# Input RMSNorm moved ahead of the projection: x loaded per row block, scaled in SBUF before the transposes, output scaling removed, start-up order of the engines rearranged

A Trainium2 kernel in raw Bass, reviewed for correctness before it was run.

## The reference

~~~python
import math
import jax
import jax.numpy as jnp
from jax import lax
import numpy as np
D_MODEL = 2048
BATCH = 1
SEQ = 256
DEPTH = 1
CHUNK = 64
NORM_EPS = 1e-6
RWKV_HEAD_DIM = 64
RWKV_HEADS = D_MODEL // RWKV_HEAD_DIM
RWKV_DECAY_LORA = 96
RWKV_AAA_LORA = 96
RWKV_GATE_LORA = 256
RWKV_GN_EPS = 64e-5
GDN_HEAD_DIM = 128
GDN_HEADS = D_MODEL // GDN_HEAD_DIM
GDN_CONV = 4
D_FF = -(-8 * D_MODEL // (3 * 256)) * 256
RWKV_SPLITS = (D_MODEL, D_MODEL, D_MODEL, RWKV_DECAY_LORA, RWKV_AAA_LORA, RWKV_GATE_LORA)
RWKV_COLS = sum(RWKV_SPLITS)
IN_SPLITS = (RWKV_COLS, 3 * D_MODEL, D_MODEL, GDN_HEADS, GDN_HEADS, D_MODEL, D_MODEL)
IN_COLS = sum(IN_SPLITS)
kernel_name = 'hybrid_rwkv7_gdn_sandwich_block'
def _split(t, sizes):
    return jnp.split(t, [int(s) for s in np.cumsum(sizes)[:-1]], axis=-1)
def rmsnorm(x, w, eps=NORM_EPS):
    xf = x.astype(jnp.float32)
    y = xf * lax.rsqrt(jnp.mean(xf * xf, axis=-1, keepdims=True) + eps)
    return (y * w.astype(jnp.float32)).astype(x.dtype)
def l2norm(x, eps=1e-6):
    xf = x.astype(jnp.float32)
    return xf * lax.rsqrt(jnp.sum(xf * xf, axis=-1, keepdims=True) + eps)
def token_shift(x):
    return jnp.pad(x, ((0, 0), (1, 0), (0, 0)))[:, :-1]
def causal_depthwise_conv(x, w):
    k_width, chans = w.shape
    return lax.conv_general_dilated(
        x, w[:, None, :].astype(x.dtype), window_strides=(1,),
        padding=[(k_width - 1, 0)], dimension_numbers=('NWC', 'WIO', 'NWC'),
        feature_group_count=chans)
def rwkv7_recurrence(r, w, k, v, a, b):
    bsz, _, heads, n = r.shape
    def step(state, inp):
        r_t, w_t, k_t, v_t, a_t, b_t = inp
        sa = jnp.einsum('bhvk,bhk->bhv', state, a_t)
        state = (state * w_t[:, :, None, :] + sa[..., None] * b_t[:, :, None, :]
                 + v_t[..., None] * k_t[:, :, None, :])
        return state, jnp.einsum('bhvk,bhk->bhv', state, r_t)
    xs = tuple(jnp.moveaxis(t, 1, 0) for t in (r, w, k, v, a, b))
    s0 = jnp.zeros((bsz, heads, n, n), jnp.float32)
    _, y = lax.scan(step, s0, xs)
    return jnp.moveaxis(y, 0, 1)
def gated_delta_rule_chunked(q, k, v, g, beta):
    bsz, seq, heads, dk = q.shape
    dv = v.shape[-1]
    n_chunks = seq // CHUNK
    def blocks(t):
        t = t.reshape((bsz, n_chunks, CHUNK, heads) + t.shape[3:])
        return jnp.moveaxis(t, 3, 1)
    q, k, v, g, beta = blocks(q), blocks(k), blocks(v), blocks(g), blocks(beta)
    gc = jnp.cumsum(g, axis=-1)
    causal = jnp.tril(jnp.ones((CHUNK, CHUNK), bool))
    strict = jnp.tril(jnp.ones((CHUNK, CHUNK), bool), -1)
    decay = jnp.exp(jnp.where(causal, gc[..., :, None] - gc[..., None, :], -jnp.inf))
    kb = k * beta[..., None]
    vb = v * beta[..., None]
    lower = jnp.where(strict, jnp.einsum('bhncd,bhnsd->bhncs', kb, k) * decay, 0.0)
    eye = jnp.eye(CHUNK, dtype=q.dtype)
    tmat = lax.linalg.triangular_solve(eye + lower, jnp.broadcast_to(eye, lower.shape),
                                       left_side=True, lower=True)
    u = tmat @ vb
    wk = tmat @ (kb * jnp.exp(gc)[..., None])
    qk = jnp.einsum('bhncd,bhnsd->bhncs', q, k) * decay
    q_dec = q * jnp.exp(gc)[..., None]
    k_dec = k * jnp.exp(gc[..., -1:] - gc)[..., None]
    g_last = jnp.exp(gc[..., -1])
    def step(state, inp):
        u_i, w_i, qk_i, qd_i, kd_i, gl_i = inp
        v_new = u_i - w_i @ state
        o_i = qd_i @ state + qk_i @ v_new
        state = state * gl_i[..., None, None] + jnp.swapaxes(kd_i, -1, -2) @ v_new
        return state, o_i
    xs = tuple(jnp.moveaxis(t, 2, 0) for t in (u, wk, qk, q_dec, k_dec, g_last))
    s0 = jnp.zeros((bsz, heads, dk, dv), jnp.float32)
    _, o = lax.scan(step, s0, xs)
    o = jnp.moveaxis(o, 0, 2)
    return jnp.moveaxis(o, 1, 3).reshape(bsz, seq, heads, dv)
def hybrid_layer(x, norm_mix_pre, norm_mix_post, norm_ffn_pre, norm_ffn_post, w_in,
                 rwkv_mix, rwkv_w0, rwkv_w2, rwkv_a0, rwkv_a2, rwkv_g2, rwkv_k_k, rwkv_k_a,
                 rwkv_r_k, rwkv_ln_w, rwkv_ln_b, gdn_conv_w, gdn_a_log, gdn_dt_bias,
                 gdn_norm_w, w_out, ffn_w_gate, ffn_w_up, ffn_w_down):
    bsz, seq, d = x.shape
    f32 = jnp.float32
    rwkv_heads = lambda t: t.reshape(bsz, seq, RWKV_HEADS, RWKV_HEAD_DIM)
    gdn_heads = lambda t: t.reshape(bsz, seq, GDN_HEADS, GDN_HEAD_DIM)
    xn = rmsnorm(x, norm_mix_pre)
    p = (xn @ w_in).astype(f32)
    p_rwkv, p_qkv, p_z, p_beta, p_alpha, p_gate_a, p_gate_b = _split(p, IN_SPLITS)
    p_rwkv = p_rwkv + (token_shift(p_rwkv) - p_rwkv) * rwkv_mix.astype(f32)
    r, k, v, lw, la, lg = _split(p_rwkv, RWKV_SPLITS)
    w_log = -jax.nn.softplus(-(rwkv_w0.astype(f32) + jnp.tanh(lw) @ rwkv_w2.astype(f32))) - 0.5
    decay = jnp.exp(-jnp.exp(w_log))
    a = jax.nn.sigmoid(rwkv_a0.astype(f32) + la @ rwkv_a2.astype(f32))
    out_gate = jax.nn.sigmoid(lg) @ rwkv_g2.astype(f32)
    kk = l2norm(rwkv_heads(k * rwkv_k_k.astype(f32)))
    k = k * (1.0 + (a - 1.0) * rwkv_k_a.astype(f32))
    rh, kh, vh, ah = rwkv_heads(r), rwkv_heads(k), rwkv_heads(v), rwkv_heads(a)
    y = rwkv7_recurrence(rh, rwkv_heads(decay), kh, vh, -kk, kk * ah)
    mu = jnp.mean(y, axis=-1, keepdims=True)
    var = jnp.mean(jnp.square(y - mu), axis=-1, keepdims=True)
    y = ((y - mu) * lax.rsqrt(var + RWKV_GN_EPS)).reshape(bsz, seq, d) * rwkv_ln_w.astype(f32) + rwkv_ln_b.astype(f32)
    bonus = jnp.sum(rh * kh * rwkv_r_k.astype(f32), axis=-1, keepdims=True) * vh
    y_a = (y + bonus.reshape(bsz, seq, d)) * out_gate
    qkv = jax.nn.silu(causal_depthwise_conv(p_qkv, gdn_conv_w.astype(f32)))
    q, k, v = _split(qkv, (d, d, d))
    q = l2norm(gdn_heads(q)) * GDN_HEAD_DIM ** -0.5
    k = l2norm(gdn_heads(k))
    beta = jax.nn.sigmoid(p_beta)
    g = -jnp.exp(gdn_a_log.astype(f32)) * jax.nn.softplus(p_alpha + gdn_dt_bias.astype(f32))
    o = gated_delta_rule_chunked(q, k, gdn_heads(v), g, beta)
    o = rmsnorm(o, gdn_norm_w) * jax.nn.silu(gdn_heads(p_z))
    y_b = o.reshape(bsz, seq, d)
    mixed = jax.nn.sigmoid(p_gate_a) * y_a + jax.nn.sigmoid(p_gate_b) * y_b
    x = x + rmsnorm(mixed.astype(x.dtype) @ w_out, norm_mix_post)
    xn = rmsnorm(x, norm_ffn_pre)
    hidden = jax.nn.silu(xn @ ffn_w_gate) * (xn @ ffn_w_up)
    return x + rmsnorm(hidden @ ffn_w_down, norm_ffn_post)
def setup_inputs(seed: int = 0) -> dict:
    key = jax.random.key(seed)
    ks = jax.random.split(key, 26)
    L, D = DEPTH, D_MODEL
    nrm = lambda kk, shape, s: s * jax.random.normal(kk, shape, jnp.float32)
    gain = lambda kk, shape: 1.0 + nrm(kk, shape, 0.05)
    dt = jnp.exp(jax.random.uniform(ks[21], (L, GDN_HEADS), jnp.float32, math.log(1e-3), math.log(1e-1)))
    return {
        'x': nrm(ks[0], (BATCH, SEQ, D), 1.0),
        'norm_mix_pre': gain(ks[1], (L, D)),
        'norm_mix_post': gain(ks[2], (L, D)),
        'norm_ffn_pre': gain(ks[3], (L, D)),
        'norm_ffn_post': gain(ks[4], (L, D)),
        'w_in': nrm(ks[5], (L, D, IN_COLS), D ** -0.5),
        'rwkv_mix': jax.random.uniform(ks[6], (L, RWKV_COLS), jnp.float32),
        'rwkv_w0': jnp.linspace(-5.0, 1.0, D, dtype=jnp.float32)[None, :] + nrm(ks[7], (L, D), 0.1),
        'rwkv_w2': nrm(ks[8], (L, RWKV_DECAY_LORA, D), 0.1 * RWKV_DECAY_LORA ** -0.5),
        'rwkv_a0': nrm(ks[9], (L, D), 0.1),
        'rwkv_a2': nrm(ks[10], (L, RWKV_AAA_LORA, D), 0.1 * RWKV_AAA_LORA ** -0.5),
        'rwkv_g2': nrm(ks[11], (L, RWKV_GATE_LORA, D), RWKV_GATE_LORA ** -0.5),
        'rwkv_k_k': 0.85 + nrm(ks[12], (L, D), 0.05),
        'rwkv_k_a': gain(ks[13], (L, D)),
        'rwkv_r_k': nrm(ks[14], (L, RWKV_HEADS, RWKV_HEAD_DIM), 0.1),
        'rwkv_ln_w': gain(ks[15], (L, D)),
        'rwkv_ln_b': nrm(ks[16], (L, D), 0.02),
        'gdn_conv_w': nrm(ks[17], (L, GDN_CONV, 3 * D), GDN_CONV ** -0.5),
        'gdn_a_log': jnp.log(jax.random.uniform(ks[18], (L, GDN_HEADS), jnp.float32, 1.0, 16.0)),
        'gdn_dt_bias': dt + jnp.log(-jnp.expm1(-dt)),
        'gdn_norm_w': gain(ks[19], (L, GDN_HEAD_DIM)),
        'w_out': nrm(ks[20], (L, D, D), D ** -0.5),
        'ffn_w_gate': nrm(ks[22], (L, D, D_FF), D ** -0.5),
        'ffn_w_up': nrm(ks[23], (L, D, D_FF), D ** -0.5),
        'ffn_w_down': nrm(ks[24], (L, D_FF, D), D_FF ** -0.5),
    }
def reference(x, norm_mix_pre, norm_mix_post, norm_ffn_pre, norm_ffn_post, w_in,
              rwkv_mix, rwkv_w0, rwkv_w2, rwkv_a0, rwkv_a2, rwkv_g2, rwkv_k_k, rwkv_k_a,
              rwkv_r_k, rwkv_ln_w, rwkv_ln_b, gdn_conv_w, gdn_a_log, gdn_dt_bias,
              gdn_norm_w, w_out, ffn_w_gate, ffn_w_up, ffn_w_down):
    h = x
    for l in range(DEPTH):
        h = hybrid_layer(h, norm_mix_pre[l], norm_mix_post[l], norm_ffn_pre[l], norm_ffn_post[l],
                         w_in[l], rwkv_mix[l], rwkv_w0[l], rwkv_w2[l], rwkv_a0[l], rwkv_a2[l],
                         rwkv_g2[l], rwkv_k_k[l], rwkv_k_a[l], rwkv_r_k[l], rwkv_ln_w[l],
                         rwkv_ln_b[l], gdn_conv_w[l], gdn_a_log[l], gdn_dt_bias[l],
                         gdn_norm_w[l], w_out[l], ffn_w_gate[l], ffn_w_up[l], ffn_w_down[l])
    return h
_drawn_inputs = setup_inputs
def setup_inputs(seed=0):
    import zlib
    import numpy as np
    out = dict(_drawn_inputs(seed))
    spreads = {}
    factors = {'rwkv_w2': 8.0, 'rwkv_k_k': 4.411, 'rwkv_ln_b': 5.102}
    for name, (base, spread) in spreads.items():
        noise = np.random.default_rng([zlib.crc32(name.encode()), seed]).standard_normal(out[name].shape)
        drawn = base * np.exp(spread * noise) if base else spread * noise
        out[name] = jnp.asarray(drawn.astype(out[name].dtype))
    for name, factor in factors.items():
        out[name] = (out[name] * factor).astype(out[name].dtype)
    return out
~~~

## The kernel before

This version passed the check below.

Parts that the change does not touch are left out, as marked.

~~~python
from contextlib import ExitStack
import math
import numpy as np
import concourse.bass as bass
from concourse import mybir
F32 = mybir.dt.float32
F32R = mybir.dt.float32r
I32 = mybir.dt.int32
ALU = mybir.AluOpType
ACT = mybir.ActivationFunctionType
AX = mybir.AxisListType
P = 128
D = 2048
T = 256
NT = T // P
KC = D // P
NU = D // P
CH = 64
RH = 64
BK = 32
FF = 5632
FB = FF // 512
FKC = FF // P
LORA_W, LORA_A, LORA_G = 96, 96, 256
COL_LORA = 3 * D
COL_QKV = 3 * D + LORA_W + LORA_A + LORA_G
COL_Z = COL_QKV + 3 * D
COL_BETA = COL_Z + D
COL_GATE = COL_BETA + 32
NORM_EPS = 1e-6
GN_EPS = 64e-5
KAPPA = math.exp(-0.5)
PW = 384
QU = 24
QL = 16
LW = 480
QBUF = 4
LEAD = 2
FIRST = 18
(MIX_R, MIX_K, MIX_V, W0, A0, K_K, K_A, R_K) = range(8)
TAP = (8, 11, 16, 19)
NORM1, NORM2 = 14, 15
OMM, OKA, HW0, HA0 = 22, 25, 26, 27
NPAR = 28
class Steps:
    def __init__(self, sem, names):
        self.sem, self.names, self.n, self.next = sem, list(names), len(names), 0
# ... lines 48 to 54 left out
    def step(self, name, ins):
        ins.then_inc(self.sem, self.at(name))
def rsqrt_names(tag):
    return [f"{tag}{i}" for i in range(11)]
def rsqrt(nc, dve, done, tag, unit, y, v, t, lag=0):
    names = iter(rsqrt_names(tag))
    def step(ins):
        name = next(names)
        done.step(name, ins)
        dve.wait_ge(done.sem, done.after(name, unit, lag))
    step(nc.vector.tensor_scalar(y.bitcast(I32), v.bitcast(I32), -0.5, 1597463007.0, ALU.mult, ALU.add))
    step(nc.vector.tensor_scalar(v, v, -0.5, None, ALU.mult))
    for _ in range(3):
        step(nc.vector.tensor_tensor(t, y, y, ALU.mult))
        step(nc.vector.tensor_tensor(t, t, v, ALU.mult))
        step(nc.vector.scalar_tensor_tensor(y, t, 1.5, y, ALU.add, ALU.mult))
def build(nc, a, out):
    with ExitStack() as ctx:
        def sb(name, shape, dt=F32, c=ctx):
            return c.enter_context(nc.sbuf_tensor(name, shape, dt))
        def sem(name):
            return ctx.enter_context(nc.semaphore(name))
        ps = ctx.enter_context(nc.psum_tensor("ps", [P, 8, 512], F32))
        xh = sb("xh", [P, KC, T], F32R)
        xl = sb("xl", [P, KC, T], F32R)
        ident = sb("ident", [P, P])
        par = sb("par", [P, NPAR, NU])
        par2 = par[:].rearrange("p a b -> p (a b)")
        rx = sb("rx", [P, NT])
        keep = sb("keep", [P, KC, T])
        mixT = keep
        weights_in = [sem(f"weights_in{i}") for i in range(3)]
        small_in = sem("small_in")
        rows_in = sem("rows_in")
        tiles = sem("tiles")
        x_in = [sem(f"x_in{i}") for i in range(2)]
        masks_made = sem("masks_made")
        hi_ready, lo_ready = sem("hi_ready"), sem("lo_ready")
        quantum_done, pass_out = sem("quantum_done"), sem("pass_out")
        front_sem = [sem(f"{e}_front") for e in ("pe", "act", "dve", "pool")]
        back_sem = [sem(f"{e}_back") for e in ("pe", "act", "dve", "pool")]
        lora_in, gate_in, lnw_in, lnb_in = sem("lora_in"), sem("gate_in"), sem("lnw_in"), sem("lnb_in")
        w_in3 = a["w_in"][0].rearrange("(kc p) n -> p kc n", p=P)
        mix_ctx = ctx.enter_context(ExitStack())
        def mb(name, shape, dt=F32):
            return sb(name, shape, dt, mix_ctx)
        raw = [mb(f"raw{i}", [P, 8, PW]) for i in range(3)]
        pu = mb("pu", [P, NT, 3 * PW])
        hi = [mb(f"hi{i}", [P, 2, PW], F32R) for i in range(QBUF)]
        lo = [mb(f"lo{i}", [P, 2, PW], F32R) for i in range(QBUF)]
        tlw = mb("tlw", [LORA_W, T])
        tla = mb("tla", [LORA_A, T])
# ... lines 107 to 123 left out
        def columns(j, u):
# ... lines 125 to 128 left out
            return [COL_Z + u * P, COL_GATE + u * P, COL_GATE + D + u * P]
        def load_unit_weights(sp, u):
            for i in range(6):
                j, half = i // 2, i % 2
                fill = 4 + i
                sp.wait_ge(lo_ready, 24 * u + (4 * fill - 8))
                for seg, col in enumerate(columns(j, u)):
                    sp.dma_start(raw[fill % 3][:, :, seg * P:(seg + 1) * P],
                                 w_in3[:, 8 * half:8 * half + 8, bass.ds(col, P)]
                                 ).then_inc(weights_in[fill % 3], 16)
        def count(u, q):
            return q if u is None else QU * u + (QL + q)
        def raw_quantum(u, q):
            if u is None:
                return raw[(q // 4) % 3][:].rearrange("p a b -> p (a b)")[:, LW * (q % 4):LW * (q % 4) + LW]
            return raw[(q // 4 + 1) % 3][:, 2 * (q % 4):2 * (q % 4) + 2, :]
        def split_of(tiles_, u, q):
            if u is None:
                return tiles_[q % QBUF][:].rearrange("p a b -> p (a b)")[:, 0:LW]
            return tiles_[q % QBUF][:]
        def split_hi(act, u, q):
            fill = q // 4 + (0 if u is None else 4)
            arrived = 48 * (fill // 3 + 1)
            act.wait_ge(weights_in[fill % 3], arrived if u is None else 96 * u + arrived)
            if not (u is None and q < QBUF):
                act.wait_ge(quantum_done, count(u, q + 1 - QBUF))
            nc.scalar.activation(split_of(hi, u, q), raw_quantum(u, q), ACT.Copy).then_inc(hi_ready, 1)
        def split_lo(dve, u, q):
            dve.wait_ge(hi_ready, count(u, q + 1))
            nc.vector.tensor_tensor(split_of(lo, u, q), raw_quantum(u, q),
                                    split_of(hi, u, q).bitcast(F32), ALU.subtract).then_inc(lo_ready, 1)
        def product(o, kc, t, high, low):
            xs = slice(t * P, (t + 1) * P)
            nc.tensor.matmul(o, xh[:, kc, xs], high, start=kc == 0, stop=False)
            nc.tensor.matmul(o, xh[:, kc, xs], low, start=False, stop=False)
            return nc.tensor.matmul(o, xl[:, kc, xs], high, start=False, stop=kc == KC - 1)
        def project(pe, u, q):
            j = q // 8
            if q % 8 == 0 and not (isinstance(u, int) and u + j == 0):
                pe.wait_ge(pass_out, 3 * u + (2 + j))
            pe.wait_ge(lo_ready, count(u, q + 1))
            for k in range(2):
                for t in range(NT):
                    last = product(ps[:, 6 + t, 0:PW], 2 * (q % 8) + k, t, hi[q % QBUF][:, k, :], lo[q % QBUF][:, k, :])
            last.then_inc(quantum_done, 1)
        def project_lora(pe, q):
            pe.wait_ge(lo_ready, count(None, q + 1))
            for t in range(NT):
                last = product(ps[:, 4 + t, 0:LW], q, t, split_of(hi, None, q), split_of(lo, None, q))
            last.then_inc(quantum_done, 1)
        def take_out(act, u, j):
            act.wait_ge(quantum_done, count(u, 8 * (j + 1)))
            for t in range(NT):
                last = nc.scalar.activation(pu[:, t, (j % 3) * PW:(j % 3 + 1) * PW], ps[:, 6 + t, 0:PW], ACT.Copy,
                                            scale=rx[:, t:t + 1])
            last.then_inc(pass_out, 1)
        def pass_columns(u, j):
            return 3 * u + (3 + j)
        G8 = range(KC // 2)
        pre_dve = Steps(sem("pre_dve"), ["par"] + [f"lo{g}" for g in G8] + ["var"] + rsqrt_names("rs")
                        + ["omm", "oka", "hw0", "ha0", "lomm0", "lomm1", "lomm2", "lomm3", "gnw"]
                        + ["shift0", "shift1", "shift2", "shift3", "tlg", "beta", "y", "ymax", "yabs", "sp", "g"])
        pre_act = Steps(sem("pre_act"), [f"hi{g}" for g in G8] + ["ss0", "ss1"]
                        + ["un0", "un1", "un2", "un3", "tlw", "tla", "tlg", "beta", "alog", "exp", "ln"])
        pre_pe = Steps(sem("pre_pe"), ["par"] + [f"x{g}" for g in G8] + ["lora"])
        def transpose_x_pe(pe, done, src, read_out, groups=G8):
            for g in groups:
                if g >= 4:
                    pe.wait_ge(read_out.sem, read_out.after(f"lo{g - 4}"))
                for k in range(2):
                    for t in range(NT):
                        last = nc.tensor.transpose(ps[:, g % 4, k * T + t * P:k * T + (t + 1) * P],
                                                   src[:, t, (2 * g + k) * P:(2 * g + k + 1) * P], ident[:])
                done.step(f"x{g}", last)
        def transpose_x_act(act, done, turned, weight, groups=G8):
            for g in groups:
                act.wait_ge(turned.sem, turned.after(f"x{g}"))
                for k in range(2):
                    kc = 2 * g + k
                    last = nc.scalar.activation(xh[:, kc, :], ps[:, g % 4, k * T:(k + 1) * T], ACT.Copy,
                                                scale=par[:, weight, kc:kc + 1])
                done.step(f"hi{g}", last)
        def transpose_x_dve(dve, done, high, weight, groups=G8):
            for g in groups:
                dve.wait_ge(high.sem, high.after(f"hi{g}"))
                for k in range(2):
                    kc = 2 * g + k
                    last = nc.vector.scalar_tensor_tensor(
                        xl[:, kc, :], ps[:, g % 4, k * T:(k + 1) * T], par[:, weight, kc:kc + 1],
                        xh[:, kc, :].bitcast(F32), ALU.mult, ALU.subtract)
                done.step(f"lo{g}", last)
        w2s = mb("w2s", [LORA_W, P])
        a2s = mb("a2s", [LORA_A, P])
# ... lines 222 to 228 left out
            g2 = a["rwkv_g2"][0].rearrange("(k p) n -> p k n", p=P)
            eng.dma_start(g2s[:], g2[:, :, bass.ds(u * P, P)]).then_inc(gate_in, 16)
        def load_lnw(eng, u):
            eng.dma_start(lnw[:], a["rwkv_ln_w"][0][bass.ds(u * P, P)].partition_broadcast(P)).then_inc(lnw_in, 16)
        def load_lnb(eng, u):
            eng.dma_start(lnb[:], a["rwkv_ln_b"][0][bass.ds(u * P, P)].partition_broadcast(P)).then_inc(lnb_in, 16)
        N_SMALL = 7
        N_ROWS = 14
        with ExitStack() as c1:
            def tb(name, shape, dt=F32):
                return sb(name, shape, dt, c1)
            xt = tb("xt", [P, NT, D])
            junk = tb("junk", [P, D])
            prow = [tb(f"prow{i}", [P, P]) for i in range(3)]
            ss = tb("ss", [P, NT])
            rt = tb("rt", [P, NT])
            lp = tb("lp", [P, NT, 480])
            lmix = tb("lmix", [P, 4])
            lomm = tb("lomm", [P, 4])
            lf = tb("lf", [P, 4, T])
            alog = tb("alog", [P, NU])
            dtb = tb("dtb", [P, NU])
            sp1 = tb("sp1", [P, NT, NU])
            sp2 = tb("sp2", [P, NT, NU])
            wide = tb("wide", [P, P])
            lora_cols = ((0, LORA_W), (LORA_W, LORA_A), (LORA_W + LORA_A, P), (LORA_W + LORA_A + P, P))
            def rows(v):
                return v.rearrange("(u p) -> u p", p=P)
            mix = a["rwkv_mix"][0]
            with nc.Block() as block:
                @block.sync
                def _(sp):
                    x2d = a["x"][0].rearrange("(t p) n -> p t n", p=P)
                    for i in range(2):
                        sp.dma_start(xt[:, :, i * D // 2:(i + 1) * D // 2], x2d[:, :, i * D // 2:(i + 1) * D // 2]
                                     ).then_inc(x_in[i], 16)
                    for fill in range(4):
                        if fill >= 3:
                            sp.wait_ge(lo_ready, 4 * fill - 8)
                        for at, col, n in ((0, COL_LORA, 224), (224, COL_LORA + 224, 224), (448, COL_BETA, 32)):
                            to = raw[fill % 3][:].rearrange("p a b -> p (a b)")[:, 0:4 * LW]
                            sp.dma_start(to.rearrange("p (k n) -> p k n", k=4)[:, :, at:at + n],
                                         w_in3[:, 4 * fill:4 * fill + 4, col:col + n]
                                         ).then_inc(weights_in[fill % 3], 16)
                    load_unit_weights(sp, 0)
                @block.gpsimd
                def _(pool):
                    made = [0]
                    def chain(ins):
                        made[0] += 1
                        ins.then_inc(masks_made, 1)
# ... lines 280 to 320 left out
                    nc.gpsimd.memset(st_eps[:, 0:4], GN_EPS)
                    nc.gpsimd.memset(st_eps[:, 4:6], NORM_EPS)
                @block.scalar
                def _(act):
                    A, D_, Pe = pre_act, pre_dve, pre_pe
                    vecs = [mix[0:D], mix[D:2 * D], mix[2 * D:3 * D], a["rwkv_w0"][0], a["rwkv_a0"][0],
                            a["rwkv_k_k"][0], a["rwkv_k_a"][0], a["rwkv_r_k"][0].rearrange("h n -> (h n)")]
                    act.dma_start(prow[1][96:112, :], rows(a["norm_mix_pre"][0])).then_inc(rows_in, 16)
                    act.dma_start(prow[1][112:128, :], rows(a["norm_ffn_pre"][0])).then_inc(rows_in, 16)
                    conv = a["gdn_conv_w"][0]
                    for i in range(2):
                        act.dma_start(prow[1][48 * i:48 * i + 48, :], rows(conv[i])).then_inc(rows_in, 16)
                        act.dma_start(prow[2][48 * i:48 * i + 48, :], rows(conv[2 + i])).then_inc(rows_in, 16)
                    for i, v in enumerate(vecs):
                        act.dma_start(prow[0][16 * i:16 * i + 16, :], rows(v)).then_inc(rows_in, 16)
                    act.wait_ge(D_.sem, D_.after("par"))
                    transpose_x_act(act, A, Pe, NORM1, range(0, 6))
                    split_hi(act, None, 0)
                    transpose_x_act(act, A, Pe, NORM1, range(6, 7))
                    split_hi(act, None, 1)
                    transpose_x_act(act, A, Pe, NORM1, range(7, 8))
                    for q in (2, 3, 4):
                        split_hi(act, None, q)
                    for t in range(NT):
                        if t:
                            act.wait_ge(A.sem, A.after("ss0"))
                        A.step(f"ss{t}", nc.scalar.activation(junk[:], xt[:, t, :], ACT.Square,
                                                              accum_out=ss[:, t:t + 1]))
                    with nc.allow_non_contiguous_dma(reason="a few hundred single values"):
                        for i, (c0, n) in enumerate(lora_cols):
                            act.dma_start(lmix[0:n, i:i + 1],
                                          mix[3 * D + c0:3 * D + c0 + n].rearrange("(p a) -> p a", a=1)
                                          ).then_inc(small_in, 16)
                    act.dma_start(alog[:], a["gdn_a_log"][0].partition_broadcast(P)).then_inc(small_in, 16)
                    act.dma_start(dtb[:], a["gdn_dt_bias"][0].partition_broadcast(P)).then_inc(small_in, 16)
                    act.dma_start(gnw[:], a["gdn_norm_w"][0].partition_broadcast(P)).then_inc(small_in, 16)
                    for q in range(5, QL):
                        split_hi(act, None, q)
                    load_lora(act, 0)
                    load_gate(act, 0)
                    load_lnw(act, 0)
                    load_lnb(act, 0)
                    for q in range(2):
                        split_hi(act, 0, q)
                    act.wait_ge(quantum_done, QL)
                    act.wait_ge(D_.sem, D_.after("rs10"))
                    for t in range(NT):
                        nc.scalar.activation(lp[:, t, :], ps[:, 4 + t, 0:LW], ACT.Copy,
                                             scale=rx[:, t:t + 1]).then_inc(pass_out, 1)
                    for q in range(2, 6):
                        split_hi(act, 0, q)
                    act.wait_ge(Pe.sem, Pe.after("lora"))
                    act.wait_ge(D_.sem, D_.after("lomm3"))
                    for i, (_, n) in enumerate(lora_cols):
                        A.step(f"un{i}", nc.scalar.activation(
                            lf[0:n, i, :], ps[0:n, i // 2, (i % 2) * T:(i % 2 + 1) * T], ACT.Copy,
                            scale=lomm[0:n, i:i + 1]))
                    split_hi(act, 0, 6)
                    act.wait_ge(D_.sem, D_.after("shift3"))
                    A.step("tlw", nc.scalar.activation(tlw[:], lf[0:LORA_W, 0, :], ACT.Tanh))
                    A.step("tla", nc.scalar.activation(tla[:], lf[0:LORA_A, 1, :], ACT.Copy))
                    A.step("tlg", nc.scalar.activation(tlg[:], lf[:, 2:4, :], ACT.Tanh, scale=0.5))
                    act.wait_ge(pass_out, 2)
                    A.step("beta", nc.scalar.activation(bg[:, :, 0, :], lp[:, :, 448:464], ACT.Tanh, scale=0.5))
                    A.step("alog", nc.scalar.activation(alog[:], alog[:], ACT.Exp))
                    for q in range(7, 10):
                        split_hi(act, 0, q)
                    take_out(act, 0, 0)
                    act.wait_ge(D_.sem, D_.after("yabs"))
                    A.step("exp", nc.scalar.activation(sp1[:], sp1[:], ACT.Exp))
                    act.wait_ge(A.sem, A.after("exp"))
                    A.step("ln", nc.scalar.activation(sp1[:], sp1[:], ACT.Ln, bias=1.0))
                    for q in range(10, FIRST + LEAD):
                        split_hi(act, 0, q)
                        if q == 17:
                            take_out(act, 0, 1)
                @block.vector
                def _(dve):
                    A, D_, Pe = pre_act, pre_dve, pre_pe
                    def step(name, ins):
                        D_.step(name, ins)
                        dve.wait_ge(D_.sem, D_.after(name))
                    dve.wait_ge(Pe.sem, Pe.after("par"))
                    step("par", nc.vector.tensor_copy(par2[:, 0:352], ps[:, 7, 0:352]))
                    transpose_x_dve(dve, D_, A, NORM1, range(0, 6))
                    split_lo(dve, None, 0)
                    transpose_x_dve(dve, D_, A, NORM1, range(6, 7))
                    split_lo(dve, None, 1)
                    transpose_x_dve(dve, D_, A, NORM1, range(7, 8))
                    for q in (2, 3, 4, 5):
                        split_lo(dve, None, q)
                    dve.wait_ge(A.sem, A.after("ss1"))
                    step("var", nc.vector.tensor_scalar(ss[:], ss[:], 1.0 / D, NORM_EPS, ALU.mult, ALU.add))
                    rsqrt(nc, dve, D_, "rs", 0, rx[:], ss[:], rt[:])
                    for q in (6, 7, 8):
                        split_lo(dve, None, q)
                    for name, src, dst, num, f0, f1 in (("omm", MIX_R, OMM, 3, -1.0, 1.0), ("oka", K_A, OKA, 1, -1.0, 1.0),
                                                        ("hw0", W0, HW0, 1, 0.5, 0.0), ("ha0", A0, HA0, 1, 0.5, 0.0)):
                        step(name, nc.vector.tensor_scalar(par[:, dst:dst + num, :], par[:, src:src + num, :], f0, f1,
                                                           ALU.mult, ALU.add))
                    for q in (9, 10, 11):
                        split_lo(dve, None, q)
                    dve.wait_ge(small_in, 16 * N_SMALL)
                    for i, (_, n) in enumerate(lora_cols):
                        step(f"lomm{i}", nc.vector.tensor_scalar(lomm[0:n, i:i + 1], lmix[0:n, i:i + 1], -1.0, 1.0,
                                                                 ALU.mult, ALU.add))
                    step("gnw", nc.vector.tensor_scalar(gnw[:], gnw[:], 0.25, None, ALU.mult))
                    for q in range(12, QL):
                        split_lo(dve, None, q)
                    for q in range(6):
                        split_lo(dve, 0, q)
# ... lines 432 to 440 left out
                    step("beta", nc.vector.tensor_scalar(bg[:, :, 0, :], bg[:, :, 0, :], 0.5, 0.5, ALU.mult, ALU.add))
                    step("y", nc.vector.tensor_tensor(sp2[:], lp[:, :, 464:480],
                                                      dtb[:].unsqueeze(1).to_broadcast([P, NT, NU]), ALU.add))
                    step("ymax", nc.vector.tensor_scalar(sp1[:], sp2[:], 0.0, -2.0, ALU.max, ALU.mult))
# ... lines 445 to 447 left out
                    dve.wait_ge(A.sem, A.after("ln"))
                    step("sp", nc.vector.scalar_tensor_tensor(sp2[:], sp2[:], 0.0, sp1[:], ALU.max, ALU.add))
                    step("g", nc.vector.scalar_tensor_tensor(
                        bg[:, :, 1, :], sp2[:], -1.0, alog[:].unsqueeze(1).to_broadcast([P, NT, NU]),
                        ALU.mult, ALU.mult))
                    for q in range(11, FIRST + LEAD):
                        split_lo(dve, 0, q)
                @block.tensor
                def _(pe):
                    A, D_, Pe = pre_act, pre_dve, pre_pe
                    pe.wait_ge(masks_made, 2)
                    pe.wait_ge(rows_in, 16 * N_ROWS)
                    for i, nr in enumerate((P, P, 96)):
                        last = nc.tensor.transpose(ps[:, 7, P * i:P * i + nr], prow[i][0:nr, :], ident[0:nr, 0:nr])
                    Pe.step("par", last)
                    pe.wait_ge(x_in[0], 16)
                    transpose_x_pe(pe, Pe, xt, D_, range(0, 4))
                    pe.wait_ge(x_in[1], 16)
                    transpose_x_pe(pe, Pe, xt, D_, range(4, 8))
                    for q in range(QL):
                        pe.wait_ge(D_.sem, D_.after(f"lo{q // 2}"))
                        project_lora(pe, q)
                    for q in range(4):
                        project(pe, 0, q)
                    pe.wait_ge(pass_out, 2)
                    for i, (c0, n) in enumerate(lora_cols):
                        for t in range(NT):
                            last = nc.tensor.transpose(
                                ps[0:n, i // 2, (i % 2) * T + t * P:(i % 2) * T + (t + 1) * P],
                                lp[:, t, c0:c0 + n], ident[:])
                    Pe.step("lora", last)
                    for q in range(4, FIRST):
                        project(pe, 0, q)
        with ExitStack() as c2:
            def tb(name, shape, dt=F32):
                return sb(name, shape, dt, c2)
            up = tb("up", [P, NPAR])
            ub = tb("ub", [P, NT, 2])
# ... lines 486 to 526 left out
            xi = tb("xi", [P, 6, BK])
            xs = tb("xs", [P, 6, BK])
            xt_ = tb("xit", [P, 6, CH])
            yc = tb("yc", [P, 6, BK // 2])
# ... lines 531 to 542 left out
            stt = tb("stt", [P, 6])
            rs = tb("rs", [P, 6])
            rst = tb("rst", [P, 6])
            LV = range(5)
            clear = (sv, xt_)
            QUADS = [slice(BK * q, BK * q + BK) for q in range(P // BK)]
            HALF = [slice(CH * h, CH * h + CH) for h in range(2)]
            CN = range(T // CH)
# ... lines 551 to 555 left out
            dve_names = (["sv"] + [f"c{j}v" for j in range(3)] + ["sr", "sk", "kx"]
                         + [f"c{j}{x}" for j in range(3) for x in "qk"]
                         + ["sig", "al", "cum", "cex", "kf", "kmod", "rr0", "pr", "silu", "nrm", "bon"]
                         + rsqrt_names("n") + ["rq", "rkx", "gcc", "dt0", "dt1", "kk", "kn", "qn",
                                               "aw", "kh", "nege", "wlast", "glast", "kb", "ap", "rr", "bh", "qde",
                                               "tb0", "tb1", "g", "tn0", "tn1", "tn2", "tn3", "xm", "xi", "xs", "tk0", "tk1"]
                         + [f"{x}{i}" for i in range(4) for x in "yxa"]
                         + ["ga", "gz", "gb"])
# ... lines 564 to 566 left out
            act_back = ([f"{x}{c}" for c in CN for x in ("r", "wa", "wb", "ua", "ub", "ya", "yb", "o")
                         if not (x in ("wa", "wb") and c in (0, 3))] + ["ysq", "osq", "mT"])
            dve_back = ([f"{x}{c}" for c in CN for x in ("g", "vn", "sa", "sb", "sg")
                         if not (x == "g" and c == 0) and not (x in ("sa", "sb", "sg") and c == 3)]
                        + ["ys", "nm", "yc", "yv", "ov", "st1", "st2"] + rsqrt_names("r")
                        + ["yn", "ylw", "ybv", "yg", "yga", "mix"])
            E, A, V, G = (Steps(m, names) for m, names in zip(front_sem, (pe_names, act_names, dve_names, pool_names)))
            EB, AB, VB, GB = (Steps(m, names) for m, names in
# ... lines 575 to 644 left out
            def mix_pe(pe, u, prev, more):
# ... lines 646 to 655 left out
                def after(steps, name):
                    wait(pe, steps, name, u)
                pe.wait_ge(pass_out, pass_columns(u, 1))
                if prev:
                    wait(pe, A, "xf1", u, 1)
# ... lines 661 to 823 left out
            def mix_act(act, u, prev, more):
# ... lines 825 to 834 left out
                def after(steps, name):
                    wait(act, steps, name, u)
                def fn(name, o, i, f=ACT.Copy, **kw):
                    A.step(name, nc.scalar.activation(o, i, f, **kw))
                fill(1)
# ... lines 840 to 1245 left out
            with nc.Block() as block:
                @block.sync
                def _(sp):
                    with sp.Fori(1, NU) as u:
                        load_unit_weights(sp, u)
# ... lines 1251 to 1280 left out
        CB = 512
        NB = D // CB
# ... lines 1283 to 1295 left out
        def stage_hi(act, s, n, src):
            if not (isinstance(n, int) and n < 2):
                act.wait_ge(s.used, n - 1)
            nc.scalar.activation(whi[s.par][:], src, ACT.Copy).then_inc(s.hi, 1)
            s.par ^= 1
        def stage_lo(dve, s, n, src):
            dve.wait_ge(s.hi, n + 1)
            nc.vector.tensor_tensor(wlo[s.par][:], src, whi[s.par][:].bitcast(F32), ALU.subtract).then_inc(s.lo, 1)
            s.par ^= 1
        def stage_mm(pe, s, n, left_hi, left_lo, o, first, last):
            pe.wait_ge(s.lo, n + 1)
            for k in range(2):
                for t in range(NT):
# ... lines 1309 to 1318 left out
        post_dve = ["sum", "var"] + rsqrt_names("p") + ["n0", "n1", "a0", "a1"]
        def post_norm_act(act, A, junk, used, n):
            act.wait_ge(used, n)
            for t in range(NT):
# ... lines 1323 to 1344 left out
        with ExitStack() as c3:
# ... lines 1346 to 1348 left out
            S = Stream("out")
            x1_in, row_in = sem("x1_in"), sem("row_in")
            A = Steps(sem("out_act"), ["xh"] + post_act + ["ss0", "ss1", "xs0", "xs1"] + [f"hi{g}" for g in G8])
            V = Steps(sem("out_dve"), ["xl"] + post_dve + ["v2"] + rsqrt_names("q") + [f"lo{g}" for g in G8])
            E = Steps(sem("out_pe"), [f"x{g}" for g in G8])
            w3 = a["w_out"][0].rearrange("(kc p) n -> p kc n", p=P)
            QB = KC // 2
            def quantum(q):
                return wr[:, (q // 2) % 4, 2 * (q % 2):2 * (q % 2) + 2, :]
            with nc.Block() as block:
                @block.sync
                def _(sp):
                    def load(b, i):
                        sp.dma_start(wr[:, i, :, :], w3[:, 4 * i:4 * i + 4, bass.ds(b * CB, CB)]
                                     ).then_inc(S.landed[i], 16)
                    for i in range(4):
                        load(0, i)
                    sp.dma_start(x1[:], a["x"][0].rearrange("(t p) n -> p t n", p=P)).then_inc(x1_in, 16)
                    sp.dma_start(row[:], a["norm_mix_post"][0].partition_broadcast(P)).then_inc(row_in, 16)
                    with sp.Fori(1, NB) as b:
                        for i in range(4):
                            sp.wait_ge(S.lo, b * QB + 2 * i + 2 - QB)
                            load(b, i)
                @block.scalar
                def _(act):
# ... lines 1374 to 1384 left out
                    for t in range(NT):
                        act.wait_ge(V.sem, V.after(f"a{t}"))
                        if t:
                            act.wait_ge(A.sem, A.after("ss0"))
                        A.step(f"ss{t}", nc.scalar.activation(junk[:], x2[:, t, :], ACT.Square,
                                                              accum_out=ssx[:, t:t + 1]))
# ... lines 1391 to 1396 left out
                def _(dve):
# ... lines 1398 to 1407 left out
                    post_norm_dve(dve, A, V, y1[:], x1[:], x2)
                    dve.wait_ge(A.sem, A.after("ss1"))
                    V.step("v2", nc.vector.tensor_scalar(ssx[:], ssx[:], 1.0 / D, NORM_EPS, ALU.mult, ALU.add))
                    dve.wait_ge(V.sem, V.after("v2"))
# ... lines 1412 to 1414 left out
                def _(pe):
                    S.par = 0
                    pe.wait_ge(V.sem, V.after("xl"))
                    with pe.Fori(0, NB) as b:
                        for q in range(QB):
                            stage_mm(pe, S, b * QB + q, xh[:, 2 * q:2 * q + 2, :], xl[:, 2 * q:2 * q + 2, :],
                                     lambda t: ps[:, bass.ds(b * NT + t, 1), :], q == 0, q == QB - 1)
                    pe.wait_ge(A.sem, A.after("xs1"))
                    transpose_x_pe(pe, E, y1, V)
        hidT = sb("hidT", [P, FKC, T])
# ... lines 1425 to 1430 left out
        S = Stream("ffn")
# ... lines 1432 to 1436 left out
        A = Steps(sem("ffn_act"), post_act)
        V = Steps(sem("ffn_dve"), post_dve)
# ... lines 1439 to 1441 left out
        QF = 2 * (KC // 2)
        QD = QF * FB
        JD = FKC // 2
# ... lines 1445 to 1448 left out
        with nc.Block() as block:
            @block.sync
            def _(sp):
                def load(jb, f, first):
                    if not (first and f < 4):
                        sp.wait_ge(S.lo, jb * QF + 2 * f - 6)
                    w = wg if f < 4 else wu
                    kc = 4 * (f % 4)
                    sp.dma_start(wr[:, f % 4, :, :], w[:, kc:kc + 4, bass.ds(jb * CB, CB)]
                                 ).then_inc(S.landed[f % 4], 16)
                for f in range(8):
                    load(0, f, True)
                sp.dma_start(row[:], a["norm_ffn_post"][0].partition_broadcast(P)).then_inc(row2_in, 16)
                with sp.Fori(1, FB) as jb:
                    for f in range(8):
                        load(jb, f, False)
                def load_down(j, s, split):
                    sp.wait_ge(S.lo, split)
                    src = wd[j] if isinstance(j, int) else wd[bass.ds(j, 1)].rearrange("o p k n -> p (o k) n")
                    sp.dma_start(wr[:, 2 * s:2 * s + 2, :, :].rearrange("p k a c -> p k (a c)"), src
# ... lines 1469 to 1471 left out
                with sp.Fori(1, JD // 2) as jj:
                    for s in range(2):
                        load_down(jj * 2 + s, s, jj * (2 * NB) + (QD + (s + 1) * NB - 2 * NB))
                sp.wait_ge(V.sem, V.after("a1"))
                sp.dma_start(out[0].rearrange("(t p) n -> p t n", p=P), y2[:]).then_inc(result_out, 16)
                sp.wait_ge(result_out, 16)
            @block.scalar
            def _(act):
# ... lines 1480 to 1485 left out
                def block_act(jb, first):
                    for q in range(QF):
# ... lines 1488 to 1492 left out
                        if q == 9:
                            act.wait_ge(S.used, jb * QF + QF // 2)
                            nc.scalar.activation(tg_[:], ps[:, 0:2, :], ACT.Tanh, scale=0.5).then_inc(tanh_done, 1)
                block_act(0, True)
                with act.Fori(1, FB) as jb:
                    block_act(jb, False)
                store(FB - 1)
                def down_act(j, s, n, landed):
                    if not isinstance(j, int):
                        act.wait_ge(S.used, n - NB)
                    nc.scalar.activation(hh[s][:], hidT[:, bass.ds(j * 2, 2), :], ACT.Copy).then_inc(left_hi, 1)
                    act.wait_ge(down_in[s], landed)
                    for b in range(NB):
# ... lines 1506 to 1583 left out
_INS = ["x", "norm_mix_pre", "norm_mix_post", "norm_ffn_pre", "norm_ffn_post", "w_in", "rwkv_mix", "rwkv_w0",
        "rwkv_w2", "rwkv_a0", "rwkv_a2", "rwkv_g2", "rwkv_k_k", "rwkv_k_a", "rwkv_r_k", "rwkv_ln_w", "rwkv_ln_b",
        "gdn_conv_w", "gdn_a_log", "gdn_dt_bias", "gdn_norm_w", "w_out", "ffn_w_gate", "ffn_w_up", "ffn_w_down"]
def kernel(**inputs):
# ... lines 1588 to 1591 left out
    for name in _INS:
        v = np.ascontiguousarray(inputs[name])
        arrays[f"in_{name}"] = v
        aps[name] = nc.dram_tensor(f"in_{name}", v.shape, mybir.dt.from_np(v.dtype), kind="ExternalInput").ap()
    out = nc.dram_tensor("out_x", (1, T, D), F32, kind="ExternalOutput").ap()
# ... lines 1597 to 1600 left out
~~~

## The change

The change applies the 1/rms factor to x once, in SBUF, before x is transposed and split into high and low parts. The projections then need no per-row scale when they leave PSUM. x now arrives as two row blocks with a semaphore each, so ScalarE can sum squares and VectorE can normalise block 0 while block 1 is still handled. TensorE transposes six groups up front and fits the last two between the first LoRA quanta. `rx` becomes a short-lived tensor of the opening phase.

~~~diff
--- before.py
+++ after.py
@@ -79,9 +79,8 @@
         xl = sb("xl", [P, KC, T], F32R)
         ident = sb("ident", [P, P])
         par = sb("par", [P, NPAR, NU])
         par2 = par[:].rearrange("p a b -> p (a b)")
-        rx = sb("rx", [P, NT])
         keep = sb("keep", [P, KC, T])
         mixT = keep
         weights_in = [sem(f"weights_in{i}") for i in range(3)]
         small_in = sem("small_in")
@@ -178,18 +177,18 @@
             last.then_inc(quantum_done, 1)
         def take_out(act, u, j):
             act.wait_ge(quantum_done, count(u, 8 * (j + 1)))
             for t in range(NT):
-                last = nc.scalar.activation(pu[:, t, (j % 3) * PW:(j % 3 + 1) * PW], ps[:, 6 + t, 0:PW], ACT.Copy,
-                                            scale=rx[:, t:t + 1])
+                last = nc.scalar.activation(pu[:, t, (j % 3) * PW:(j % 3 + 1) * PW], ps[:, 6 + t, 0:PW], ACT.Copy)
             last.then_inc(pass_out, 1)
         def pass_columns(u, j):
             return 3 * u + (3 + j)
         G8 = range(KC // 2)
-        pre_dve = Steps(sem("pre_dve"), ["par"] + [f"lo{g}" for g in G8] + ["var"] + rsqrt_names("rs")
+        pre_dve = Steps(sem("pre_dve"), ["par", "var0"] + rsqrt_names("rs0_") + ["xs0", "var1"] + rsqrt_names("rs1_") + ["xs1"]
+                        + [f"lo{g}" for g in G8]
                         + ["omm", "oka", "hw0", "ha0", "lomm0", "lomm1", "lomm2", "lomm3", "gnw"]
                         + ["shift0", "shift1", "shift2", "shift3", "tlg", "beta", "y", "ymax", "yabs", "sp", "g"])
-        pre_act = Steps(sem("pre_act"), [f"hi{g}" for g in G8] + ["ss0", "ss1"]
+        pre_act = Steps(sem("pre_act"), ["ss0", "ss1"] + [f"hi{g}" for g in G8]
                         + ["un0", "un1", "un2", "un3", "tlw", "tla", "tlg", "beta", "alog", "exp", "ln"])
         pre_pe = Steps(sem("pre_pe"), ["par"] + [f"x{g}" for g in G8] + ["lora"])
         def transpose_x_pe(pe, done, src, read_out, groups=G8):
             for g in groups:
@@ -240,8 +239,9 @@
             xt = tb("xt", [P, NT, D])
             junk = tb("junk", [P, D])
             prow = [tb(f"prow{i}", [P, P]) for i in range(3)]
             ss = tb("ss", [P, NT])
+            rx = tb("rx", [P, NT])
             rt = tb("rt", [P, NT])
             lp = tb("lp", [P, NT, 480])
             lmix = tb("lmix", [P, 4])
             lomm = tb("lomm", [P, 4])
@@ -257,12 +257,10 @@
             mix = a["rwkv_mix"][0]
             with nc.Block() as block:
                 @block.sync
                 def _(sp):
-                    x2d = a["x"][0].rearrange("(t p) n -> p t n", p=P)
-                    for i in range(2):
-                        sp.dma_start(xt[:, :, i * D // 2:(i + 1) * D // 2], x2d[:, :, i * D // 2:(i + 1) * D // 2]
-                                     ).then_inc(x_in[i], 16)
+                    for t in range(NT):
+                        sp.dma_start(xt[:, t, :], a["x"][0][t * P:(t + 1) * P, :]).then_inc(x_in[t], 16)
                     for fill in range(4):
                         if fill >= 3:
                             sp.wait_ge(lo_ready, 4 * fill - 8)
                         for at, col, n in ((0, COL_LORA, 224), (224, COL_LORA + 224, 224), (448, COL_BETA, 32)):
@@ -332,21 +330,21 @@
                         act.dma_start(prow[1][48 * i:48 * i + 48, :], rows(conv[i])).then_inc(rows_in, 16)
                         act.dma_start(prow[2][48 * i:48 * i + 48, :], rows(conv[2 + i])).then_inc(rows_in, 16)
                     for i, v in enumerate(vecs):
                         act.dma_start(prow[0][16 * i:16 * i + 16, :], rows(v)).then_inc(rows_in, 16)
-                    act.wait_ge(D_.sem, D_.after("par"))
+                    for t in range(NT):
+                        act.wait_ge(x_in[t], 16)
+                        if t:
+                            act.wait_ge(A.sem, A.after("ss0"))
+                        A.step(f"ss{t}", nc.scalar.activation(junk[:], xt[:, t, :], ACT.Square,
+                                                              accum_out=ss[:, t:t + 1]))
                     transpose_x_act(act, A, Pe, NORM1, range(0, 6))
                     split_hi(act, None, 0)
                     transpose_x_act(act, A, Pe, NORM1, range(6, 7))
                     split_hi(act, None, 1)
                     transpose_x_act(act, A, Pe, NORM1, range(7, 8))
                     for q in (2, 3, 4):
                         split_hi(act, None, q)
-                    for t in range(NT):
-                        if t:
-                            act.wait_ge(A.sem, A.after("ss0"))
-                        A.step(f"ss{t}", nc.scalar.activation(junk[:], xt[:, t, :], ACT.Square,
-                                                              accum_out=ss[:, t:t + 1]))
                     with nc.allow_non_contiguous_dma(reason="a few hundred single values"):
                         for i, (c0, n) in enumerate(lora_cols):
                             act.dma_start(lmix[0:n, i:i + 1],
                                           mix[3 * D + c0:3 * D + c0 + n].rearrange("(p a) -> p a", a=1)
@@ -362,12 +360,10 @@
                     load_lnb(act, 0)
                     for q in range(2):
                         split_hi(act, 0, q)
                     act.wait_ge(quantum_done, QL)
-                    act.wait_ge(D_.sem, D_.after("rs10"))
                     for t in range(NT):
-                        nc.scalar.activation(lp[:, t, :], ps[:, 4 + t, 0:LW], ACT.Copy,
-                                             scale=rx[:, t:t + 1]).then_inc(pass_out, 1)
+                        nc.scalar.activation(lp[:, t, :], ps[:, 4 + t, 0:LW], ACT.Copy).then_inc(pass_out, 1)
                     for q in range(2, 6):
                         split_hi(act, 0, q)
                     act.wait_ge(Pe.sem, Pe.after("lora"))
                     act.wait_ge(D_.sem, D_.after("lomm3"))
@@ -401,18 +397,21 @@
                         D_.step(name, ins)
                         dve.wait_ge(D_.sem, D_.after(name))
                     dve.wait_ge(Pe.sem, Pe.after("par"))
                     step("par", nc.vector.tensor_copy(par2[:, 0:352], ps[:, 7, 0:352]))
+                    for t in range(NT):
+                        one = slice(t, t + 1)
+                        dve.wait_ge(A.sem, A.after(f"ss{t}"))
+                        step(f"var{t}", nc.vector.tensor_scalar(ss[:, one], ss[:, one], 1.0 / D, NORM_EPS, ALU.mult, ALU.add))
+                        rsqrt(nc, dve, D_, f"rs{t}_", 0, rx[:, one], ss[:, one], rt[:, one])
+                        D_.step(f"xs{t}", nc.vector.tensor_scalar(xt[:, t, :], xt[:, t, :], rx[:, one], None, ALU.mult))
                     transpose_x_dve(dve, D_, A, NORM1, range(0, 6))
                     split_lo(dve, None, 0)
                     transpose_x_dve(dve, D_, A, NORM1, range(6, 7))
                     split_lo(dve, None, 1)
                     transpose_x_dve(dve, D_, A, NORM1, range(7, 8))
                     for q in (2, 3, 4, 5):
                         split_lo(dve, None, q)
-                    dve.wait_ge(A.sem, A.after("ss1"))
-                    step("var", nc.vector.tensor_scalar(ss[:], ss[:], 1.0 / D, NORM_EPS, ALU.mult, ALU.add))
-                    rsqrt(nc, dve, D_, "rs", 0, rx[:], ss[:], rt[:])
                     for q in (6, 7, 8):
                         split_lo(dve, None, q)
                     for name, src, dst, num, f0, f1 in (("omm", MIX_R, OMM, 3, -1.0, 1.0), ("oka", K_A, OKA, 1, -1.0, 1.0),
                                                         ("hw0", W0, HW0, 1, 0.5, 0.0), ("ha0", A0, HA0, 1, 0.5, 0.0)):
@@ -459,15 +458,15 @@
                     pe.wait_ge(rows_in, 16 * N_ROWS)
                     for i, nr in enumerate((P, P, 96)):
                         last = nc.tensor.transpose(ps[:, 7, P * i:P * i + nr], prow[i][0:nr, :], ident[0:nr, 0:nr])
                     Pe.step("par", last)
-                    pe.wait_ge(x_in[0], 16)
-                    transpose_x_pe(pe, Pe, xt, D_, range(0, 4))
-                    pe.wait_ge(x_in[1], 16)
-                    transpose_x_pe(pe, Pe, xt, D_, range(4, 8))
+                    pe.wait_ge(D_.sem, D_.after("xs1"))
+                    transpose_x_pe(pe, Pe, xt, D_, range(0, 6))
                     for q in range(QL):
                         pe.wait_ge(D_.sem, D_.after(f"lo{q // 2}"))
                         project_lora(pe, q)
+                        if q < 2:
+                            transpose_x_pe(pe, Pe, xt, D_, range(6 + q, 7 + q))
                     for q in range(4):
                         project(pe, 0, q)
                     pe.wait_ge(pass_out, 2)
                     for i, (c0, n) in enumerate(lora_cols):
~~~

## The check

The check is the build for the chip, then a run in the instruction-level simulator with its race detector on. The run must end, and the outputs must be finite and agree with the reference within bounds. The ways it can end:

A. it passes
B. a data race: two accesses to the same memory (SBUF, PSUM or DRAM) that nothing orders, a PSUM bank conflict among them
C. a semaphore race: a wait that different increments can meet, or an increment or clear that is not ordered with a wait and can change what the wait sees
D. deadlock or hang: instructions wait on each other for ever, whether the build finds the cycle, the simulator stops, or the run times out
E. NaN or inf turns up in an output or on the way
F. wrong values: finite, but they differ from the reference by more than the check allows
G. a read of memory that was never written or still holds another tile's data, or an access out of bounds
H. the build refuses the kernel: no space, an operand or instruction that the hardware rules do not allow, or a check of the builder such as low-precision accumulation
I. the chip stops the program with an error

## The review, before the run

**`xt`, now rewritten in place.**
- The writers are the two DMAs, then VectorE's `xs{t}`. The readers are ScalarE's Square and TensorE's transposes.
- ScalarE waits `x_in[t]` for 16. VectorE waits `A.after(f"ss{t}")` before it touches that block.
- TensorE waits `D_.after("xs1")`. VectorE is the only incrementer of that semaphore, so the count cannot be reached without xs0 having completed. TensorE's dropped `x_in` waits are therefore covered transitively.
- `ss1` reading block 1 while `xs0` writes block 0 touches disjoint bytes.
- The in-place `tensor_scalar` has identical input and output patterns, not a partial overlap.
- The residual is reloaded from DRAM into `x1`, so scaling `xt` does not corrupt it.

**`ss`, `rx`, `rt`.**
- Each is used as a `[P,1]` slice per t.
- Every rsqrt step waits for itself, so `rx[:, one]` has landed before `xs{t}` reads it as a scalar.
- `xs0` has no wait of its own, but the t=1 chain touches only column 1.
- `junk` keeps its ss0 wait.

**Step order.**
- `pre_dve` lists par, var0, 11 names, xs0, var1, 11 names, xs1, then lo0..lo7. rsqrt emits 2+3·3 = 11 steps, and the issue order matches.
- That puts xs0 at 14 and xs1 at 27.
- `pre_act` lists ss0, ss1, hi0..hi7, and the code agrees.
- `pre_pe` still issues x0..x7 in order, with x6 after LoRA quantum 0 and x7 after quantum 1.

**`par`.** ScalarE's direct wait for "par" is gone. Its first read of `par` follows `Pe.after("x0")`. x0 follows xs1, and xs1 follows the waited par step, so the read is ordered.

**Deadlock.**
- TensorE runs x0..x5, where x4 and x5 wait lo0 and lo1.
- It then runs quantum 0, which needs lo_ready ≥ 1. VectorE gives that after lo5 and hi_ready 1, and ScalarE gives hi_ready 1 after hi5. None of these needs x6.
- x6 then waits lo2, which is already done. hi6, split 1 and lo6 follow.
- Quantum 1 needs lo_ready ≥ 2. VectorE's split_lo(1) follows lo6, which needs only x6.
- x7 waits lo3, and ScalarE's hi7 follows. Quantum 2 needs lo1 and lo_ready 3, and lo_ready 3 comes after lo7.
- `split_hi` of quantum 4 needs quantum_done ≥ 1, already given. The chain closes without a cycle.
- All 14 row DMAs are issued before ScalarE's first x wait, so "par" on TensorE is not blocked.

**PSUM.**
- Transposes use banks 0–3 and the LoRA sums use banks 4 and 5, so interleaving x6 and x7 cannot clear an open group's written bits.
- x6 overwrites bank 2 after lo2, and x7 overwrites bank 3 after lo3. Each lo follows its hi, so both readers are finished.
- Bank 7 is read by the par copy long before `project` writes it.

**Counts elsewhere.** `pass_out` still gets two increments from `lp` and one per `take_out`. `hi_ready`, `lo_ready`, `quantum_done` and `weights_in` are unchanged.

**Numerics.**
- Row scaling commutes with the product over columns. Both exits, `lp` and `take_out`, lose their scale, so nothing in the shown code is scaled twice or left unscaled.
- The norm weight is still applied at the transpose through `par[:, weight, ...]`.
- The high/low split is relative, so precision is unchanged apart from one fp32 rounding.
- ss, rx and rt are written before they are read, and ss stays positive through NORM_EPS.

**Build.** The shapes `[P, D]` agree on both sides of the new DMA. Moving an 8-byte-per-partition tensor does not raise the peak. Engine operands start at partition 0.

**Least trusted place.** The line `rx = tb("rx", [P, NT])` now ends with the opening context. A use of `rx` in the unshown output-stage normalisation would read freed bytes. The shown users are only the opening rsqrt, the `xs{t}` scaling, `lp` and `take_out`, and the last two no longer read it. The output stage has its own `ssx`, so a leftover use is unlikely.

Chances: A 91%, B 2%, C 1%, D 1%, E 0.5%, F 2.5%, G 1%, H 0.8%, I 0.2%.

Forecast: A.

## The result

The version passed the check.

## An earlier try

An earlier version of this change deadlocked:

~~~text
DeadlockException: Deadlock detected!
simulate(): machine quiescent with 47 timeline(s) still parked — deadlock:
  core 0 I-1030: parked on SemWait { wait: SyncWait { sync_type: semaphore, id: 96, ant_name: Some("barrier_Pool_Activation_PE_DVE_SP_gather"), wait_mode: sem_ge_imm, wait_value: Some(4), wait_reg: None }, receive_overhead_ns: 8 }
  core 0 I-252: parked on SemWait { wait: SyncWait { sync_type: semaphore, id: 127, ant_name: Some("pre_pe"), wait_mode: sem_ge_imm, wait_value: Some(7), wait_reg: None }, receive_overhead_ns: 8 }
  core 0 I-253: parked on DeviceAcquire { device: Engine { engine: Activation, component: WAIT_STAGE }, role: OTHER, parts: DeviceParts { mask: 65535, mode: 0 } }
  core 0 I-255: parked on DeviceAcquire { device: Engine { engine: Activation, component: WAIT_STAGE }, role: OTHER, parts: DeviceParts { mask: 65535, mode: 0 } }
  core 0 I-257: parked on DeviceAcquire { device: Engine { engine: Activation, component: WAIT_STAGE }, role: OTHER, parts: DeviceParts { mask: 65535, mode: 0 } }
  core 0 I-258: parked on DeviceAcquire { device: Engine { engine: Activation, component: WAIT_STAGE }, role: OTHER, parts: DeviceParts { mask: 65535, mode: 0 } }
[cut]
~~~

From that version to this one:

~~~diff
--- before.py
+++ after.py
@@ -454,24 +454,24 @@
                 @block.tensor
                 def _(pe):
                     A, D_, Pe = pre_act, pre_dve, pre_pe
                     pe.wait_ge(masks_made, 2)
                     pe.wait_ge(rows_in, 16 * N_ROWS)
                     for i, nr in enumerate((P, P, 96)):
                         last = nc.tensor.transpose(ps[:, 7, P * i:P * i + nr], prow[i][0:nr, :], ident[0:nr, 0:nr])
                     Pe.step("par", last)
                     pe.wait_ge(D_.sem, D_.after("xs1"))
-                    transpose_x_pe(pe, Pe, xt, D_, range(0, 5))
+                    transpose_x_pe(pe, Pe, xt, D_, range(0, 6))
                     for q in range(QL):
                         pe.wait_ge(D_.sem, D_.after(f"lo{q // 2}"))
                         project_lora(pe, q)
-                        if q < 3:
-                            transpose_x_pe(pe, Pe, xt, D_, range(5 + q, 6 + q))
+                        if q < 2:
+                            transpose_x_pe(pe, Pe, xt, D_, range(6 + q, 7 + q))
                     for q in range(4):
                         project(pe, 0, q)
                     pe.wait_ge(pass_out, 2)
                     for i, (c0, n) in enumerate(lora_cols):
                         for t in range(NT):
                             last = nc.tensor.transpose(
                                 ps[0:n, i // 2, (i % 2) * T + t * P:(i % 2) * T + (t + 1) * P],
                                 lp[:, t, c0:c0 + n], ident[:])
                     Pe.step("lora", last)
~~~

## Which parts matter

Each of these was run through the same check:

- the change without its part at lines 261 to 336 (from `x2d = a["x"][0].rearrange("(t p) n -> p t n", p=P)`) of the kernel before: was refused by the build ("AssertionError: ('hi0', 'ss0') /   line 337, in _: transpose_x_act(act, A, Pe, NORM1, range(0, 6)) /   line 209, in transpose_x_act: done.step(f"hi{g}", last)")
- the change without its part at lines 344 to 369 (from `for t in range(NT):`) of the kernel before: was refused by the build ("AssertionError: ('ss0', 'un0') /   line 321, in build: @block.scalar /   line 350, in _: A.step(f"ss{t}", nc.scalar.activation(junk[:], xt[:, t, :], ACT.Square,")

## Why

**Order of three engines around the LoRA quanta.** This was the riskiest place, and the earlier try settles it.
- ScalarE runs `transpose_x_act(act, A, Pe, NORM1, range(0, 6))` before `split_hi(act, None, 0)`.
- VectorE runs `transpose_x_dve(dve, D_, A, NORM1, range(0, 6))` before `split_lo(dve, None, 0)`.
- TensorE's `project_lora` waits `lo_ready` for `count(None, q + 1)`, so quantum 0 needs 1.

The earlier try issued x0 to x4, then quantum 0, and only then x5. In code order, TensorE stood at quantum 0's `lo_ready` wait with x5 behind it. ScalarE stood at hi5 with split 0 behind it. VectorE could not pass lo5 to reach split 0. TensorE therefore waited for VectorE, VectorE for ScalarE, and ScalarE for TensorE. The tool shows a wait on `pre_pe` for 7. With "par" as 1 and x0 as 2, 7 is x5.

The passing version issues `range(0, 6)` first. Then x6 comes after quantum 0 and x7 after quantum 1. Split 1 follows group 6 on both other engines, and quantum 1 needs `lo_ready` 2. Split 2 follows group 7, and quantum 2 needs 3. Each of these two groups thus comes just before the first quantum that depends on it. Moving x6 behind quantum 1, or x7 behind quantum 2, would close the same cycle (not run).

x4 to x7 wait lo0 to lo3, all of which belong to groups issued earlier, so the four-bank ring adds no backward wait.

**`xt` rewritten in place.** The chain is the DMA, the Square behind `act.wait_ge(x_in[t], 16)`, the scaling behind `dve.wait_ge(A.sem, A.after(f"ss{t}"))`, then the transposes behind `pe.wait_ge(D_.sem, D_.after("xs1"))`. In `pre_dve`, xs0 is 14 and xs1 is 27. xs0 has no wait directly behind it, but the wait after `var1` asks for 15, which includes it. Waiting only for "xs0" on TensorE would have let it read block 1 too early (not run).

**`par`.** ScalarE no longer waits for it. Its first read follows x0, x0 follows xs1, and VectorE issued xs1 after waiting on "par". The same chain puts the copy out of bank 7 before `project` writes there.

**Step lists.** Two runs show that the build checks issue order against the list. Without the part at lines 261 to 336 the build stopped with `('hi0', 'ss0')`: hi0 was issued where the list expects ss0. Without the part at lines 344 to 369 it stopped with `('ss0', 'un0')`: a second ss0 came where un0 was due. Both lists agree with the code in the full change.

**Numbers.** The factor is constant along a row of x, so scaling x equals scaling that row of the product. It now acts once: `take_out` and the `lp` copy have both lost `scale=rx[:, t:t + 1]`. Keeping either would apply the factor a second time to that output while `rx` lives (not run). The residual is safe because `x1` is loaded again from `a["x"]`.

**Not settled.** No run isolates the removed scales, the dropped "par" wait or the move of `rx`; only the pass of the whole change supports them. No timing is shown, so any gain is unknown.

## On a chip

The code makes the in-place fp32 scaling of `xt` a single-source SBUF operation, which the Trainium skill's page "VectorE: DVE Perf Modes" says can use both read ports. That page's measured fault concerns partly overlapping operands, while here the input and output patterns are identical, so that measurement does not cover it. No chip run is shown, so its behaviour and speed there stay open.

## The review in hindsight

The forecast was right. The deciding step is the deadlock paragraph. It walked three engines in code order, from quantum 0's need for `lo_ready` 1 back through hi5, and concluded "None of these needs x6". It then did the same for quanta 1 and 2. The earlier try failed exactly in this chain, with x5 one place too late.

One argument was weaker than it could be. The review says bank 7 is read "long before `project` writes it", which is a remark about time, not an order. The order is there: TensorE waits for xs1, and VectorE issued xs1 after waiting on "par". The review's defence of xs0's missing wait by disjoint columns is sound; no wait on xs0 stands before `var1`, but `var1` touches only `ss`, which xs0 does not touch. The wait after `var1`, for 15, covers xs0 for the steps behind it.

## What to carry to other kernels

When work is slipped between the trips of another loop on an in-order engine, list what each trip's wait needs, back through the other engines in their code order. Anything in that list that the same engine issues must be issued before that trip's wait; in the earlier try the transpose group x5, placed one trip too late, stopped three engines. When a producer moves, compare the issue order with any step list that assigns semaphore values: both runs with a part left out were refused because the two disagreed.
